# A change to a kernel

A Trainium2 kernel in Tile. Each change is traced through the code before it is run; then its result is given, and at the end why.

## The inputs

From the reference program:

~~~python
D_MODEL = 1024
BATCH = 1
SEQ = 512
DEPTH = 2
SSM_GROUP_CH = 16
SSM_GROUPS = D_MODEL // 32
SSM_WIDTH = SSM_GROUPS * SSM_GROUP_CH
SSM_STATE = 64
DT_MIN = 1e-3
DT_MAX = 1e-1
EIG_CLIP = 1e-4
HEAD_DIM = 64
ATTN_HEADS = D_MODEL // 128
ATTN_WIDTH = ATTN_HEADS * HEAD_DIM
Q_BLOCK = 128
N_IN = SSM_WIDTH + 3 * ATTN_WIDTH + ATTN_HEADS + 2 * D_MODEL
D_FF = ((8 * D_MODEL + 3 * 256 - 1) // (3 * 256)) * 256
N_MOD = 6
RMS_EPS = 1e-6
kernel_name = "hybrid_s5_fox_gated_block"
_drawn_inputs = setup_inputs
def setup_inputs(seed: int = 0) -> dict:
    key = jax.random.key(seed)
    ks = jax.random.split(key, 32)
    f32 = jnp.float32
    nrm = lambda k, shape, s: jax.random.normal(k, shape, f32) * s
    L, D, G, P, H = DEPTH, D_MODEL, SSM_GROUPS, SSM_STATE, SSM_GROUP_CH
    lam_im0 = jnp.pi * jnp.arange(P, dtype=f32)
    return {
        "x": nrm(ks[0], (BATCH, SEQ, D), 1.0),
        "c": nrm(ks[1], (BATCH, D), 1.0),
        "w_ada": nrm(ks[2], (L, D, N_MOD * D), 0.5 * D ** -0.5),
        "b_ada": nrm(ks[3], (L, N_MOD * D), 0.02),
        "g_pre_mix": 1.0 + nrm(ks[4], (L, D), 0.02),
        "g_post_mix": 1.0 + nrm(ks[5], (L, D), 0.02),
        "g_pre_ffn": 1.0 + nrm(ks[6], (L, D), 0.02),
        "g_post_ffn": 1.0 + nrm(ks[7], (L, D), 0.02),
        "w_in": nrm(ks[8], (L, D, N_IN), D ** -0.5),
        "lam_re": -0.5 + nrm(ks[9], (L, G, P), 0.01),
        "lam_im": lam_im0 + nrm(ks[10], (L, G, P), 0.01),
        "log_dt": jax.random.uniform(ks[11], (L, G), f32, math.log(DT_MIN), math.log(DT_MAX)),
        "b_re": nrm(ks[12], (L, G, P, H), (2 * H) ** -0.5),
        "b_im": nrm(ks[13], (L, G, P, H), (2 * H) ** -0.5),
        "c_re": nrm(ks[14], (L, G, H, P), (2 * P) ** -0.5),
        "c_im": nrm(ks[15], (L, G, H, P), (2 * P) ** -0.5),
        "d_skip": nrm(ks[16], (L, SSM_WIDTH), 1.0),
        "w_glu": nrm(ks[17], (L, SSM_WIDTH, SSM_WIDTH), SSM_WIDTH ** -0.5),
        "b_glu": nrm(ks[18], (L, SSM_WIDTH), 0.02),
        "b_f": jax.random.uniform(ks[19], (L, ATTN_HEADS), f32, 1.0, 5.0),
        "w_pa": nrm(ks[20], (L, SSM_WIDTH, D), SSM_WIDTH ** -0.5),
        "w_pb": nrm(ks[21], (L, ATTN_WIDTH, D), ATTN_WIDTH ** -0.5),
        "w_o": nrm(ks[22], (L, D, D), D ** -0.5),
        "w_ffn_gate": nrm(ks[23], (L, D, D_FF), D ** -0.5),
        "w_ffn_up": nrm(ks[24], (L, D, D_FF), D ** -0.5),
        "w_ffn_down": nrm(ks[25], (L, D_FF, D), D_FF ** -0.5),
    }
def setup_inputs(seed=0):
    import zlib
    import numpy as np
    out = dict(_drawn_inputs(seed))
    spreads = {}
    factors = {'g_pre_mix': 5.599,
     'g_post_mix': 6.293,
     'g_pre_ffn': 5.119,
     'g_post_ffn': 6.879,
     'lam_re': 64.0,
     'lam_im': 11.197,
     'log_dt': 15.536,
     'b_re': 20.527,
     'b_im': 20.955,
     'c_re': 20.299,
     'c_im': 18.779,
     'b_glu': 8.0}
    for name, (base, spread) in spreads.items():
        noise = np.random.default_rng([zlib.crc32(name.encode()), seed]).standard_normal(out[name].shape)
        drawn = base * np.exp(spread * noise) if base else spread * noise
        out[name] = __import__('jax').numpy.asarray(drawn.astype(out[name].dtype))
    for name, factor in factors.items():
        out[name] = (out[name] * factor).astype(out[name].dtype)
    return out
~~~

## The kernel

This version passes the check below. Parts that the changes do not touch are left out, as marked.

~~~python
import contextlib
import numpy as np
import concourse.bacc as bacc
import concourse.bass as bass
import concourse.tile as tile
from concourse import mybir
from concourse.bass_utils import run_bass_kernel_spmd
from concourse.masks import make_identity
F32 = mybir.dt.float32
F32R = mybir.dt.float32r
BF16 = mybir.dt.bfloat16
I32 = mybir.dt.int32
AF = mybir.ActivationFunctionType
ALU = mybir.AluOpType
PSUM = bass.MemoryType.PSUM
L, S, D, FF = 2, 512, 1024, 2816
KT = D // 128
FT = FF // 128
H = 8
NP = 16
ROUND = 12582912.0
VB_ADA, VG1, VG2, VG3, VG4, VBG, VBF, VD = 0, 48, 56, 64, 72, 80, 84, 85
NV = 89
class Weave:
    def __init__(self, tc):
        self.tc = tc
        self.t = 0.0
        self.side = []
    def add(self, gen, delay=0.0, lift=0):
        self.side.append([self.t + delay, gen, lift])
    def step(self, e):
        try:
            with self.tc.high_priority(offset=e[2]) if e[2] else contextlib.nullcontext():
                e[0] = self.t + next(e[1])
        except StopIteration:
            self.side.remove(e)
    def poll(self):
        for e in list(self.side):
            if e[0] <= self.t:
                self.step(e)
    def wait(self, cond):
        while not cond():
            e = min(self.side, key=lambda e: e[0])
            self.t = max(self.t, e[0])
            self.step(e)
    def run(self, jobs, look=11.0, ring=3):
        i, ahead, held, got = 0, 0.0, 0, []
        for k, (cost, (_, n), prep, body) in enumerate(jobs):
# ... lines 49 to 58 left out
def trunk(tc, a, out, dbg=None):
    nc = tc.nc
    v, g, sc, te = nc.vector, nc.gpsimd, nc.scalar, nc.tensor
    W = Weave(tc)
    def mm(o, lhsT, rhs, **kw):
        te.matmul(o, lhsT, rhs, **kw)
        n = rhs.free_size()
        if any(kw.get("tile_position", (0, 0))):
            W.t += 0.025
        else:
            W.t += n / 2400 * (1 if rhs.dtype != F32 else 2 if kw.get("is_transpose") else 4)
    with contextlib.ExitStack() as ctx:
        ctx.enter_context(tc.manual_schedule(engines={mybir.EngineType.PE}))
        cp = ctx.enter_context(tc.tile_pool(name="cp", bufs=1))
        wp = ctx.enter_context(tc.tile_pool(name="wp", bufs=2))
        bp = ctx.enter_context(tc.tile_pool(name="bp", bufs=1))
        qp = ctx.enter_context(tc.tile_pool(name="qp", bufs=11))
        tp = ctx.enter_context(tc.tile_pool(name="tp", bufs=4))
        sp = ctx.enter_context(tc.tile_pool(name="sp", bufs=4))
        pg = ctx.enter_context(tc.tile_pool(name="pg", bufs=4, space=PSUM))
        ps = ctx.enter_context(tc.tile_pool(name="ps", bufs=2, space=PSUM))
        def slot(i, dt=F32, name="b", shape=(128, 4, 512)):
            return bp.tile(list(shape), dt, tag=f"slot{i}", name=name)
        def quad(shape=(128, 2, 512), dt=F32, name="p"):
            return qp.tile(list(shape), dt, tag="quad", name=name)
        def tmp(shape=(128, 512), dt=F32, name="t"):
            return tp.tile(list(shape), dt, tag="tmp", name=name)
        def ch(name="c"):
            return tp.tile([128, 2, 256], F32, tag="ch", name=name, bufs=4)
        def half(name="f"):
            return tp.tile([128, 256], F32, tag="half", name=name, bufs=3)
        def gps(name="gp"):
            return pg.tile([128, 512], F32, tag="g", name=name)
        def mps(name="mp"):
            return ps.tile([128, 512], F32, tag="m", name=name)
        def aps(name="ap"):
            return ps.tile([128, 512], F32, tag="s", name=name)
        xT = cp.tile([128, KT, S], F32, name="xT")
        vec = cp.tile([128, L, NV], F32, name="vec")
        lam = cp.tile([128, 3, L * NP], F32, name="lam")
        cc = cp.tile([128, KT], F32, name="cc")
# ... lines 100 to 104 left out
        ident = cp.tile([128, 128], F32, name="ident")
        make_identity(nc, ident)
        ones = cp.tile([128, 32], F32, name="ones")
        g.memset(ones, 1.0)
        eye4 = cp.tile([128, 128], F32, name="eye4")
# ... lines 110 to 112 left out
        cond = cp.tile([128, KT], F32, name="cond")
        sc.activation(cond, cc, AF.Silu)
        mod = cp.tile([128, L, 48], F32, name="mod")
        modg = cp.tile([128, L, 4, 8], F32, name="modg")
        hbg = cp.tile([128, L, 4], F32, name="hbg")
        v.tensor_scalar(hbg, vec[:, :, VBG:VBG + 4], 0.5, None, ALU.mult)
        have = set()
        def derive(l, m, c0, c1):
            sl = mod[:, l, 8 * m + c0:8 * m + c1]
            def gv(at):
                return vec[:, l, at + c0:at + c1]
            if m == 1:
# ... lines 125 to 151 left out
        def ada_later(ns, pace):
            for n in ns:
                l, m = divmod(n, 6)
                for hf in range(2):
                    acc = sp.tile([128, 512], F32, tag="acc", name="acc", bufs=1)
                    for q in range(4):
                        w = wp.tile([128, 1024], F32, tag="wraw", name="aw", bufs=3)
                        nc.sync.dma_start(w, a["w_ada"][n - 2, hf, q])
                        for i in range(2):
                            kt = 2 * q + i
                            wk = w[:, 512 * i:512 * i + 512]
                            if kt == 0:
                                v.tensor_scalar(acc, wk, cond[:, 0:1], None, ALU.mult)
                            else:
                                v.scalar_tensor_tensor(acc, wk, cond[:, kt:kt + 1], acc, ALU.mult, ALU.add)
                        yield pace if q < 3 else pace + 2.0
                    p = aps("adap")
                    av = acc.rearrange("p (m j i) -> p m j i", m=4, j=4)
                    for j in range(4):
                        mm(p[32 * j:32 * j + 32, 0:128], ones, av[:, :, j, :], start=True, stop=True,
                           tile_position=(0, 32 * j))
                    tr = tmp([128, 128], name="adat")
                    v.transpose(tr, p[:, 0:128])
                    c0, c1 = 4 * hf, 4 * hf + 4
                    v.tensor_tensor(mod[:, l, 8 * m + c0:8 * m + c1],
                                    tr.rearrange("p (m r) -> p m r", r=32)[:, :, 0],
                                    vec[:, l, 8 * m + c0:8 * m + c1], ALU.add)
                    derive(l, m, c0, c1)
        def unit(src, n=1024, at=None, lo_eng=None, pin=False):
            raw = wp.tile([128, 1024], F32, tag="wraw", name="wraw", bufs=3)
            nc.sync.dma_start(raw[:, 0:n], src)
            if at is None:
                w = wp.tile([128, 2, 1024], F32R, tag="wpair", name="wpair", bufs=3)
# ... lines 185 to 192 left out
        def at_quads():
            return quad([128, 1024], F32R, "khi"), quad([128, 1024], F32R, "klo")
        def at_slot(i):
            t = slot(i, F32R, "kept", (128, 2, 1024))
            return t[:, 0], t[:, 1]
        ALL = slice(0, 512)
        HALF = (slice(0, 256), slice(256, 512))
        def gemm(p, w, xs, kts, off=0, first=True, last=True, cs=ALL):
            hi, lo = w
            n = len(kts)
            for i, kt in enumerate(kts):
                c = off + 128 * i
                xh, xl = (x[:, cs] for x in xs(kt))
                mm(p[:, cs], hi[:, c:c + 128], xh, start=(first and i == 0), stop=False)
                mm(p[:, cs], hi[:, c:c + 128], xl, start=False, stop=False)
                mm(p[:, cs], lo[:, c:c + 128], xh, start=False, stop=(last and i == n - 1))
                if cs is ALL or i % 2:
                    W.poll()
        def split_x(hi, lo, src):
            sc.copy(hi, src)
            v.tensor_tensor(lo, src, hi.bitcast(F32), ALU.subtract)
        def kpair(ts):
            return lambda kt: (ts[0][kt // 4][:, kt % 4], ts[1][kt // 4][:, kt % 4])
        H_PRIO = [300, 200, 100, 0]
        X_ENG = "vvgg"
        def rms_sums(sqs, n):
# ... lines 219 to 225 left out
            m, y, t1, t2 = (sp.tile([128, nt], F32, tag=x, name=x, bufs=2) for x in ("nm", "ny", "nt", "nu"))
            yi = sp.tile([128, nt], I32, tag="nyi", name="nyi", bufs=2)
# ... lines 228 to 240 left out
        def rms_rows(yf, n):
            y, f = yf
            q = mps("rbp")
            for t in range(n // 128):
                mm(q[:, 128 * t:128 * t + 128], y[:, t:t + 1].to_broadcast([128, 128]), ident,
                   is_transpose=True, start=True, stop=True)
            return q, f
        def rms_bcast(rows, n):
            rb = half("rb") if n == 256 else tmp(name="rb")
            sc.mul(rb, rows[0][:, 0:n], rows[1])
            return rb
        def add_sq(acc, src, k, e=None):
            n = src.shape[-1]
            if k == 0:
                sc.activation(acc, src, AF.Square)
            else:
                t = half("sqt") if n == 256 else tmp(name="sqt")
                sc.activation(t, src, AF.Square)
                (e or g).tensor_tensor(acc, acc, t, ALU.add)
        def new_h(r):
            t = [slot(i, F32R, "h") for i in r]
            return [t[0], t[2]], [t[1], t[3]]
# ... lines 263 to 288 left out
            def __init__(self, r):
                self.r, self.hs, self.made = r, None, [0, 0]
            def ready(self, hf, j=4):
                W.wait(lambda: self.made[hf] >= j)
# ... lines 293 to 338 left out
        def y_tile(l, which, ys, acc, p, m, k, cs):
            gi = 1 if which == 0 else 3
            if which:
                o = ys[m // 4][:, m % 4, cs]
                v.tensor_tensor(o, p[:, cs], o, ALU.add)
                add_sq(acc[:, cs], o, k, v if cs is not ALL else None)
                sc.activation(o, o, AF.Copy, scale=modg[:, l, gi, m:m + 1])
                return
            sc.activation(ys[m // 4][:, m % 4, cs], p[:, cs], AF.Copy, scale=modg[:, l, gi, m:m + 1])
            add_sq(acc[:, cs], p[:, cs], k, v if k > 5 else None)
        def small(name):
            return cp.tile([128, L * NP], F32, name=name)
        bank = []
        def sm():
            t, n = bank
            bank[1] = n + 1
            return t[n % 64 // 32][:, n % 32]
        def TT(x, y, op):
            o = sm()
            v.tensor_tensor(o, x, y, op)
            return o
        def TS(x, s1, op0, s2=None, op1=None):
            o = sm()
            if op1 is None:
                v.tensor_scalar(o, x, s1, None, op0)
            else:
                v.tensor_scalar(o, x, s1, s2, op0, op1)
            return o
        def STT(x, s, y, op0, op1):
            o = sm()
            v.scalar_tensor_tensor(o, x, s, y, op0, op1)
            return o
        def rnd(x, scale):
            k = TS(x, scale, ALU.mult)
            k = TS(k, ROUND, ALU.add)
            return TS(k, ROUND, ALU.subtract)
# ... lines 375 to 388 left out
        def cmul(xr, xi, yr, yi):
            re = TT(TT(xr, yr, ALU.mult), TT(xi, yi, ALU.mult), ALU.subtract)
            im = TT(TT(xr, yi, ALU.mult), TT(xi, yr, ALU.mult), ALU.add)
            return re, im
        def unitize(xr, xi):
            n = TT(TT(xr, xr, ALU.mult), TT(xi, xi, ALU.mult), ALU.add)
            f = TS(n, -0.5, ALU.mult, 1.5, ALU.add)
            return TT(xr, f, ALU.mult), TT(xi, f, ALU.mult)
        rho4 = small("rho4")
        f0 = [small("f0r"), small("f0i")]
        lpw = [cp.tile([128, L * NP, 3], F32, name=f"lpw{i}") for i in range(2)]
        lpn = [cp.tile([128, L * NP, 3], F32, name=f"lpn{i}") for i in range(2)]
        lpd = [cp.tile([128, L * NP, 4], F32, name=f"lpd{i}") for i in range(2)]
        head = cp.tile([128, 2, L * NP, 8], F32, name="head")
        phs = [[small(f"ph{k}{i}") for i in range(2)] for k in range(4)]
        def ssm_small():
            bank[:] = [[quad([128, 32, L * NP], name="bank") for _ in range(2)], 0]
            held = quad([128, 32, L * NP], name="held")
            lre = held[:, 0]
            v.tensor_scalar(lre, lam[:, 0], -1e-4, None, ALU.min)
# ... lines 409 to 428 left out
            v.tensor_copy(e, expf(ar))
            yield
            p = TS(z, 1.0 / 362880, ALU.mult)
            for c in (-1.0 / 5040, 1.0 / 120, -1.0 / 6):
# ... lines 433 to 441 left out
            v.tensor_copy(c1[1], ci)
            yield
            lp = [[lpd[i][:, :, 3 - k] for i in range(2)] for k in range(4)]
            for i in range(2):
# ... lines 446 to 450 left out
            for k in range(3):
                for i in range(2):
                    v.tensor_copy(lpw[i][:, :, k], lp[k][i])
                    v.tensor_scalar(lpn[i][:, :, k], lp[k][i], -1.0, None, ALU.mult)
            yield
            n = TT(TT(lre, lre, ALU.mult), TT(lam[:, 1], lam[:, 1], ALU.mult), ALU.add)
            inv = sm()
# ... lines 458 to 464 left out
            e2 = TT(e, e, ALU.mult)
            v.tensor_tensor(rho4, e2, e2, ALU.mult)
            cr, ci = unitize(*cmul(c1[0], c1[1], c1[0], c1[1]))
            v.memset(head[:, 0, :, 0], 1.0)
            v.memset(head[:, 1, :, 0], 0.0)
            for k in range(7):
                cr, ci = unitize(*cmul(cr, ci, cr, ci))
                if k < 3:
                    rotate(v, head, [cr, ci], 1 << k, L * NP)
                else:
                    v.tensor_copy(phs[k - 3][0], cr)
                    v.tensor_copy(phs[k - 3][1], ci)
        def rotate(e, tab, ph, n, npr):
            sh = [128, 2, npr, n]
            pb = [x.unsqueeze(1).unsqueeze(3).to_broadcast(sh) for x in ph]
            xy = quad([128, 2, 2, npr, n], name="rt")
            x, y = xy[:, 0], xy[:, 1]
            src = tab[:, :, :, 0:n]
            e.tensor_tensor(x, src, pb[0], ALU.mult)
            e.tensor_tensor(y, src, pb[1], ALU.mult)
            e.tensor_tensor(tab[:, 0, :, n:2 * n], x[:, 0], y[:, 1], ALU.subtract)
            e.tensor_tensor(tab[:, 1, :, n:2 * n], x[:, 1], y[:, 0], ALU.add)
        def ssm_quarter(l, q, st):
            ps4 = slice(NP * l + 4 * q, NP * l + 4 * q + 4)
            C = quad([128, 1024], name="C")
            bc = C[:, 0:256].rearrange("p (k a b) -> p k a b", k=4, a=4)
            b0 = C[:, 256:512].rearrange("p (k a g b) -> p k a g b", k=2, a=4, g=2)
            cxy = C[:, 512:768].rearrange("p (i k a b) -> p i k a b", i=2, k=2, a=4)
            cf = C[:, 768:896].rearrange("p (k a b) -> p k a b", k=2, a=4)
            nc.sync.dma_start(bc, a["bc"][:, l, q])
            def halves(tile, k0, k1):
                for h in range(2):
                    yield slice(64 * h, 64 * h + 64), tile[64 * h:64 * h + 64, :, k0:k1, h, :]
            def pmul(e, w, pw, pn, n, re, im, k0):
                sh = [128, 4, n, 16]
                wb = [w[:, i].unsqueeze(2).to_broadcast(sh) for i in range(2)]
                pb = [x[:, ps4].unsqueeze(3).to_broadcast(sh) for x in pw]
                qb = [x[:, ps4].unsqueeze(3).to_broadcast(sh) for x in pn]
                xy = quad([128, 4, 4, n, 16], name="pm")
                e.tensor_tensor(xy[:, 0], wb[0], pb[0], ALU.mult)
                e.tensor_tensor(xy[:, 1], wb[1], pb[1], ALU.mult)
                e.tensor_tensor(xy[:, 2], wb[0], qb[1], ALU.mult)
                e.tensor_tensor(xy[:, 3], wb[1], qb[0], ALU.mult)
                for pr, o in halves(re, k0, k0 + n):
                    e.tensor_tensor(o, xy[pr, 0], xy[pr, 1], ALU.subtract)
                for pr, o in halves(im, k0, k0 + n):
                    e.tensor_tensor(o, xy[pr, 2], xy[pr, 3], ALU.add)
            B = quad([128, 2, 4, 4, 2, 16], name="B")
            g.memset(B, 0.0)
            pmul(g, bc[:, 0:2], lpd, lpd, 4, B[:, 0], B[:, 1], 0)
            v.memset(b0, 0.0)
            for h in range(2):
                pr = slice(64 * h, 64 * h + 64)
                v.tensor_copy(b0[pr, :, :, h, :], bc[pr, 0:2])
            f = [f0[i][:, ps4].unsqueeze(1).unsqueeze(3).to_broadcast([128, 2, 4, 16]) for i in range(2)]
            v.tensor_tensor(cxy[:, 0], bc[:, 2:4], f[0], ALU.mult)
            v.tensor_tensor(cxy[:, 1], bc[:, 2:4], f[1], ALU.mult)
            v.tensor_tensor(cf[:, 0], cxy[:, 0, 0], cxy[:, 1, 1], ALU.subtract)
            v.tensor_tensor(cf[:, 1], cxy[:, 0, 1], cxy[:, 1, 0], ALU.add)
            G = quad([128, 2, 4, 4, 2, 16], name="G")
            g.memset(G, 0.0)
            pmul(v, cf, lpw, lpn, 3, G[:, 0], G[:, 1], 1)
            for h in range(2):
                pr = slice(64 * h, 64 * h + 64)
                v.tensor_copy(G[pr, 0, :, 0, h, :], cf[pr, 0])
                v.tensor_scalar(G[pr, 1, :, 0, h, :], cf[pr, 1], -1.0, None, ALU.mult)
            T = quad([128, 2, 4, 128], name="T")
            g.tensor_copy(T[:, :, :, 0:8], head[:, :, ps4])
            for k in range(4):
                rotate(g, T, [phs[k][i][:, ps4] for i in range(2)], 8 << k, 4)
            yield WAIT["b"][l]
            blt = quad([128, 2, 4, 128], name="blt")
            for i in range(2):
                p = mps("bltp")
                for j in range(4):
                    mm(p[:, 128 * j:128 * j + 128], B[:, i, j].rearrange("p a b c -> p (a b c)"),
                       ident, is_transpose=True, start=True, stop=True)
                sc.copy(blt[:, i].rearrange("p a b -> p (a b)"), p)
            yield WAIT["g"][l]
            M = quad([128, 2, 4, 128], name="M")
            g.memset(M[:, 0], 0.0)
            p = mps("mtp")
            for im in range(2):
                for j in range(4):
                    mm(p[32 * j:32 * j + 32, 0:128], b0[:, im, j].rearrange("p b c -> p (b c)"),
                       G[:, im, j].rearrange("p a b c -> p (a b c)"), start=(im == 0), stop=(im == 1),
                       tile_position=(0, 32 * j))
            row = C[:, 896:1024]
            v.scalar_tensor_tensor(row, eye4, vec[:, l, VD + q:VD + q + 1], p[:, 0:128], ALU.mult, ALU.add)
            for r in range(4):
                for j in range(4):
                    sc.copy(M[32 * r:32 * r + 32, 0, j, 32 * r:128], row[32 * j:32 * j + 32, 0:128 - 32 * r])
            while "U" not in st:
                yield 0.5
            U = st["U"]
            S_ = []
            for i in range(2):
                p = aps("sp")
                for j in range(4):
                    mm(p[:, 128 * j:128 * j + 128], blt[:, i, j], U[:, 4 * q + j], start=True, stop=True)
                S_.append(p)
            tq = [T[:, i].rearrange("p a b -> p (a b)") for i in range(2)]
            w, x = quad(name="w"), quad(name="rx")
            v.tensor_tensor(w[:, 0], S_[0], tq[0], ALU.mult)
            v.tensor_tensor(x[:, 1], S_[0], tq[1], ALU.mult)
            v.tensor_tensor(x[:, 0], S_[1], tq[1], ALU.mult)
            v.tensor_tensor(w[:, 1], S_[1], tq[0], ALU.mult)
            v.tensor_tensor(w[:, 0], w[:, 0], x[:, 0], ALU.add)
            v.tensor_tensor(w[:, 1], w[:, 1], x[:, 1], ALU.subtract)
            for i in range(2):
                for j in range(4):
                    pr = NP * l + 4 * q + j
                    o = w[:, i, 128 * j:128 * j + 128]
                    v.tensor_tensor_scan(o, rho4[:, pr:pr + 1].to_broadcast([128, 128]), o, 0.0,
                                         ALU.mult, ALU.add)
            X, x = quad([128, 2, 4, 128], name="X"), quad([128, 2, 4, 128], name="rx")
            g.memset(X[:, :, :, 0:1], 0.0)
            sv = [w[:, i].rearrange("p (a b) -> p a b", a=4)[:, :, 0:127] for i in range(2)]
            tv = [T[:, i, :, 0:127] for i in range(2)]
            Xs, xs = [X[:, i, :, 1:128] for i in range(2)], [x[:, i, :, 0:127] for i in range(2)]
            v.tensor_tensor(Xs[0], sv[0], tv[0], ALU.mult)
            v.tensor_tensor(xs[0], sv[1], tv[1], ALU.mult)
            v.tensor_tensor(Xs[0], Xs[0], xs[0], ALU.subtract)
            v.tensor_tensor(Xs[1], sv[0], tv[1], ALU.mult)
            v.tensor_tensor(xs[1], sv[1], tv[0], ALU.mult)
            v.tensor_tensor(Xs[1], Xs[1], xs[1], ALU.add)
            if q < 3:
                W.add(ssm_quarter(l, q + 1, st))
            yield WAIT["x"][l]
            p = mps("yp")
            for j in range(4):
                o = p[:, 128 * j:128 * j + 128]
                mm(o, U[:, 4 * q + j], M[:, 0, j], start=True, stop=False)
                for i in range(2):
                    mm(o, X[:, i, j], G[:, i, j].rearrange("p a b c -> p (a b c)"), start=False, stop=(i == 1))
            zn = M[:, 1].rearrange("p j (a b) -> p j a b", a=4)
            sc.activation(zn.rearrange("p j a b -> p a j b"),
                          p.rearrange("p (a j b) -> p a j b", a=4, j=4), AF.Gelu_apprx_tanh)
            yield WAIT["z"][l]
            p = mps("ztp")
            for j in range(4):
                mm(p[:, 128 * j:128 * j + 128], M[:, 1, j], ident, is_transpose=True, start=True, stop=True)
            z = st["z"]
            sc.copy(z[:, q].rearrange("p (c j) -> p j c", j=4), p.rearrange("p (j c) -> p j c", j=4))
            st["nz"] = q + 1
            if (l, q) == (0, 3):
                W.add(ada_later([2, 3, 4], 4.0))
        def u_chunks(st, un, u_slot):
            U = slot(u_slot, name="U", shape=(128, NP, 128))
            for q in range(4):
                p = mps("utp")
                for j in range(4):
                    mm(p[:, 128 * j:128 * j + 128], un[:, 4 * q + j].rearrange("p a b -> p (a b)"),
                       ident, is_transpose=True, start=True, stop=True)
                sc.copy(U[:, 4 * q:4 * q + 4].rearrange("p a b -> p (a b)"), p)
                if q < 3:
                    yield 1.2
            yield 1.5
            st["U"] = U
        jobs = []
        def job(cost, n, prep, body):
            jobs.append((cost, (n, n) if isinstance(n, int) else n, prep, body))
        def tok_part(p, w, hx, q, lhs_cols, ks=(0, 1)):
            for kk in ks:
                kt = 2 * q + kk
                wh, wl = (x[:, 512 * kk:512 * kk + 512] for x in w)
                for t in range(4):
                    xh, xl = (lhs_cols(x, t) for x in hx(kt))
                    mm(p[t], xh, wh, start=(kt == 0), stop=False)
                    mm(p[t], xh, wl, start=False, stop=False)
                    mm(p[t], xl, wh, start=False, stop=(kt == KT - 1))
                    if t % 2:
                        W.poll()
        def tok_jobs(src, st, lhs_cols, evac):
            box = []
            def body(q, w):
                if q == 0:
                    box.extend(gps("tokp") for _ in range(4))
                tok_part(box, w, st["hx"], q, lhs_cols)
                if q == 3:
                    evac(box)
            for q in range(4):
                job(5.2, 1, lambda q=q: unit(src[q]), lambda w, q=q: body(q, w))
        def chunk_cols(x, j):
            return x.rearrange("p (c j) -> p j c", j=4)[:, j]
        def u_done(st, R, p):
            un = slot(R[7], name="un", shape=(128, NP, 4, 32))
            for j in range(4):
                sc.copy(un[:, :, j], p[j].rearrange("p (a b) -> p a b", b=32))
            W.add(u_chunks(st, un, R[8]), 1.0)
        def qk_evac(st, m, p, cs):
            if m < 4:
                sc.activation(st["q"][:, m, cs], p[:, cs], AF.Copy, scale=-0.125)
            else:
                sc.copy(st["k"][:, m - 4, cs], p[:, cs])
        def qk_src(l, m):
            return a["w_q"][l, m] if m < 4 else a["w_k"][l, m - 4]
        def start_ssm(l, R, st):
            st["z"] = slot(R[9], name="z")
            st["nz"] = 0
            W.add(ssm_quarter(l, 0, st), SSMD if l == 0 else 0.0)
        def forget(l, st, fw):
            p = gps("fp")
            for kt in range(KT):
                xh, xl = st["hx"](kt)
                mm(p, fw[:, kt], xh, start=(kt == 0), stop=False)
                mm(p, fw[:, kt], xl, start=False, stop=(kt == KT - 1))
            fa, fb, fc = (tmp([8, 512], name=n) for n in ("fa", "fb", "fc"))
            sc.activation(fb, p[32:40, :], AF.Identity, bias=vec[32:40, l, VBF:VBF + 1])
            v.tensor_tensor(fa, p[0:8, :], fb, ALU.add)
# ... lines 675 to 678 left out
            v.tensor_tensor(fa, fa, fb, ALU.subtract)
            v.tensor_tensor_scan(fc, ones[0:8, 0:1].to_broadcast([8, 512]), fa, 0.0, ALU.mult, ALU.add)
            st["cum"] = tc.dram_tile([8, 512], F32, name=f"cumd{l}")
            nc.sync.dma_start(st["cum"], fc)
        def f_weights(l):
            fraw = sp.tile([128, KT, 8], F32, tag="fraw", name="fraw", bufs=1)
            nc.sync.dma_start(fraw, a["w_f"][l])
            fw = wp.tile([128, KT, 128], F32R, tag="wraw", name="fw", bufs=3)
            g.memset(fw.bitcast(F32), 0.0)
            sc.copy(fw[:, :, 0:8], fraw)
            v.tensor_tensor(fw[:, :, 32:40], fraw, fw[:, :, 0:8].bitcast(F32), ALU.subtract)
            return fw
        def attention(l, st):
# ... lines 692 to 694 left out
            def decay(hp):
                cb = cbs[hp] = [tmp(name="cb") for _ in range(2)]
                for e in range(2):
                    nc.sync.dma_start(cb[e], st["cum"][2 * hp + e:2 * hp + e + 1, :].to_broadcast([128, 512]))
# ... lines 699 to 712 left out
            def scores(hp, i):
# ... lines 714 to 728 left out
                for e in range(2):
                    s = ss[e]
                    mn, rs, rr = (sp.tile([128, 1], F32, tag=t, name=t) for t in ("mn", "rs", "rr"))
# ... lines 732 to 737 left out
            def turn(i, sx):
                n = 128 * (i + 1)
                pt = quad(name="pt")
                for e in range(2):
                    tps = mps("tps")
                    for j in range(i + 1):
                        mm(tps[:, 128 * j:128 * j + 128], sx[:, e, 128 * j:128 * j + 128], ident,
                           is_transpose=True, start=True, stop=True)
                    sc.copy(pt[:, e, 0:n], tps[:, 0:n])
                return pt
            def output(hp, i, pt):
                if i == 3:
                    ah.append(quad(dt=F32R, name="ah"))
                o = gps("ops")
                for j in range(i + 1):
                    for e in range(2):
                        h = 2 * hp + e
                        mm(o[64 * e:64 * e + 64, 0:128], vs[:, j, 64 * h:64 * h + 64],
                           pt[:, e, 128 * j:128 * j + 128], start=(j == 0), stop=(j == i),
                           tile_position=(0, 64 * e))
                cs = slice(128 * i, 128 * i + 128)
                split_x(ah[hp][:, 0, cs], ah[hp][:, 1, cs], o[:, 0:128])
# ... lines 760 to 794 left out
        def mix_jobs(l, R, st, done, nxt):
            def f_job(at):
                if at == FP[l]:
                    job(3.5, 0, lambda: f_weights(l), lambda fw: forget(l, st, fw))
            for m in range(done, 8):
                def body(w, m=m):
                    p = gps("qkp")
                    gemm(p, w, st["hx"], range(KT))
                    qk_evac(st, m, p, ALL)
                job(5.2, 1, lambda m=m: unit(qk_src(l, m)), body)
                f_job(m)
            def v_evac(p):
                st["v"] = slot(R[6], name="v")
                for t in range(4):
                    sc.copy(st["v"][:, t], p[t])
# ... lines 810 to 812 left out
            def ga_body(w, m):
                if m == 0:
                    t = slot(R[7], name="ma")
                    ma.extend(t[:, i] for i in range(4))
                if m >= 4:
                    ma.append(tp.tile([128, 512], F32, tag="ch", name="ma", bufs=4))
                p = gps("gap")
                gemm(p, w, st["hx"], range(KT))
                sc.activation(ma[m], p, AF.Tanh, scale=0.5)
# ... lines 822 to 849 left out
            def pa_body(w, m0):
                for i in range(2):
                    p = gps("pap")
                    gemm(p, w, lambda kt: (yh[kt], yl[kt]), range(4), off=512 * i)
                    o = ma[m0 + i]
                    v.scalar_tensor_tensor(o, o, 1.0, p, ALU.add, ALU.mult)
                if m0 == 6:
                    st["pa"] = True
            sgs = []
            def gb_body(w, m):
                if m % 4 == 0:
                    t = slot(R[8 + m // 4], name="sg")
                    sgs.extend(t[:, i] for i in range(4))
                p = gps("gbp")
                gemm(p, w, st["hx"], range(KT))
                sc.activation(sgs[m], p, AF.Tanh, scale=0.5)
# ... lines 866 to 889 left out
            def wo_end(p, hf, m, k, end):
                y_tile(l, 0, o_st["y"], o_st["acc"], p, m, k, HALF[hf])
                if end:
                    W.add(finish(l, 0, o_st["y"], o_st["acc"], hf, nxt), WAIT["y"][0])
            def wo_four(ws):
                W.wait(lambda: (l, 2) in have)
                o_st["y"] = [slot(R[4 + i], name="y") for i in range(2)]
                o_st["acc"] = tmp(name="sq")
                p = [gps("wop") for _ in range(4)]
                for k0, k1 in ((0, 6), (6, 8)):
                    for m in range(4):
                        o_st[m] = ws[m]
                        gemm(p[m], [x[:, 128 * k0:] for x in ws[m]], kpair(ms), range(k0, k1),
                             first=(k0 == 0), last=(k1 == KT), cs=HALF[0])
                for m in range(4):
                    wo_end(p[m], 0, m, m, False)
            def wo_body(w, hf, m, k, end):
                if hf == 0:
                    o_st[m] = w
                p = gps("wop")
                gemm(p, o_st[m], kpair(ms), range(KT), cs=HALF[hf])
                wo_end(p, hf, m, k, end)
            def wo_unit(m):
                return unit(a["w_o"][l, m], at=at_slot(R[{0: 6, 2: 8, 5: 7, 6: 9}[m]]) if m in (0, 2, 5, 6) else at_quads(),
                            lo_eng=eng[LO_O[m]])
            job(10.4, 0, lambda: [wo_unit(m) for m in range(4)], wo_four)
            for m in range(4, 8):
                job(2.6, 0, lambda m=m: wo_unit(m), lambda w, m=m: wo_body(w, 0, m, m, m == 7))
            for k, m in enumerate((1, 0, 5, 3, 2, 6, 4, 7)):
                job(2.6, 0, None, lambda _, k=k, m=m: wo_body(None, 1, m, k, k == 7))
        def ffn_jobs(l, R, prev, nxt):
            act = {}
            def hx(kt):
                return kpair(prev.hs)(kt)
            def new_act(f):
                if f == 4 or f >= 16:
                    act[f] = quad(dt=F32R, name="act")
                    return
                n = f if f < 4 else f - 1 if f < 8 else f - 8
                if n % 2 == 0:
                    t = slot(R[n // 2], F32R, "act", (128, 2, 2, 512))
                    act[f], act[f + 1] = t[:, 0], t[:, 1]
            def silu(pa, cs):
                t = tmp([128, cs.stop - cs.start], name="sil")
                sc.activation(t, pa[:, cs], AF.Silu)
                return t
            def joined(f, t, pb, cs):
                t2 = tmp([128, cs.stop - cs.start], name="actf")
                v.tensor_tensor(t2, t, pb[:, cs], ALU.mult)
                split_x(act[f][:, 0, cs], act[f][:, 1, cs], t2)
            kept = {}
            def pair_first(ws, hf):
                cs = HALF[hf]
                if hf == 0:
                    kept[0], kept[1] = ws[0:2], ws[2:4]
                    for f in range(4):
                        new_act(f)
                p = [[gps("gtp"), gps("upp")] for f in range(2)]
                for j in range(4):
                    prev.ready(hf, j + 1)
                    for f in range(2):
                        for i in range(2):
                            kts = range(2 * j, 2 * j + 2)
                            gemm(p[f][i], [x[:, 256 * j:] for x in kept[f][i]], hx, kts, first=(j == 0),
                                 last=(j == 3), cs=cs)
                    W.poll()
                for f in range(2):
                    joined(f, silu(p[f][0], cs), p[f][1], cs)
            def one(f, ws, cs):
                pa = gps("gtp")
                gemm(pa, ws[0], hx, range(KT), cs=cs)
                t = silu(pa, cs)
                pb = gps("upp")
                gemm(pb, ws[1], hx, range(KT), cs=cs)
                joined(f, t, pb, cs)
            def kept_one(f, ws, hf):
                if hf == 0:
                    kept[f] = ws
                    if f == 4:
                        new_act(f)
                one(f, kept[f], HALF[hf])
            def gu(f, at):
                return [unit(a[w][l, f], at=at[i]() if at[i] else None, lo_eng=eng[LO_F[f][i]])
                        for i, w in enumerate(("w_gate", "w_up"))]
            def in_r(i):
                return lambda: at_slot(R[i])
            job(10.4, (1, 0), lambda: gu(0, [at_quads, at_quads]) + gu(1, [at_quads, None]), lambda ws: pair_first(ws, 0))
            job(5.2, (2, 0), lambda: gu(4, [None, None]), lambda ws: kept_one(4, ws, 0))
            job(5.2, 0, lambda: gu(2, [at_quads, at_quads]), lambda ws: kept_one(2, ws, 0))
            job(5.2, 0, lambda: gu(3, [in_r(2), in_r(3)]), lambda ws: kept_one(3, ws, 0))
            job(10.4, (0, 1), None, lambda _: pair_first(None, 1))
            job(5.2, (0, 2), None, lambda _: kept_one(4, None, 1))
            job(5.2, 0, None, lambda _: kept_one(2, None, 1))
            job(5.2, 0, None, lambda _: kept_one(3, None, 1))
            box = {}
            def gate(w, f):
                p = gps("gtp")
                gemm(p, w, hx, range(KT))
                box[f] = silu(p, ALL)
                if f == 6 and l == 0:
                    W.add(ada_later(range(5, 12), 3.6))
            def up(w, f):
                new_act(f)
                p = gps("upp")
                gemm(p, w, hx, range(KT))
                joined(f, box.pop(f), p, ALL)
            d_st = {}
            def ax(kt):
                return act[kt][:, 0], act[kt][:, 1]
            def d_unit(m, k0, k1, at=None):
                return unit(a["w_down"][l, m, :, 128 * k0:128 * k1], 128 * (k1 - k0), at=at)
            def down_first(w, m):
                if m == 0:
                    d_st["y"] = [slot(R[4 + j], name="y") for j in range(2)]
                p = gps("dnp")
                gemm(p, w, ax, range(8))
                sc.copy(d_st["y"][m // 4][:, m % 4], p)
            for f in range(5, FT):
                job(5.2, 1, lambda f=f: unit(a["w_gate"][l, f]), lambda w, f=f: gate(w, f))
                if f == 8:
                    for m in range(KT):
                        job(5.2, 1, lambda m=m: d_unit(m, 0, 8), lambda w, m=m: down_first(w, m))
                job(5.2, 1, lambda f=f: unit(a["w_up"][l, f]), lambda w, f=f: up(w, f))
            cuts = [(8, 15), (15, 22)]
            def down(w, m, i, k, cs):
                if (m, i) == (0, 0):
                    W.wait(lambda: (l, 5) in have)
                    d_st["acc"] = tmp(name="sq")
                if i == 0:
                    box["p"] = gps("dnp")
                k0, k1 = cuts[i]
                gemm(box["p"], w, ax, range(k0, k1), first=(i == 0), last=(i == 1), cs=cs)
                if i == 1:
                    y_tile(l, 1, d_st["y"], d_st["acc"], box["p"], m, k, cs)
# ... lines 1024 to 1027 left out
            def half_down(w, hf, m, i, end):
                if hf == 0:
                    dk[m, i] = w
                down(dk[m, i], m, i, m, HALF[hf])
                if end:
                    W.add(finish(l, 1, d_st["y"], d_st["acc"], hf, nxt), WAIT["y"][1])
            def kept_at(m, i):
                return at_slot(R[2 * m - 2 + i]) if m < 6 else at_quads() if m == 6 else None
            for hf in range(2):
                for m in range(4, KT):
                    for i in range(2):
                        job(2.3, (hf == 0, hf) if m == 7 else 0,
                            None if hf else lambda m=m, i=i: d_unit(m, *cuts[i], at=kept_at(m, i)),
                            lambda w, hf=hf, m=m, i=i: half_down(w, hf, m, i, (m, i) == (7, 1)))
        def first_jobs(l, R, prev, st):
            kept = {}
            def first4(ws, hf):
                cs = HALF[hf]
                if hf == 0:
                    st["q"] = slot(R[4], name="q")
                    for m in range(4):
                        kept[m] = ws[m]
                p = [gps("qkp") for _ in range(4)]
                for j in range(4):
                    prev.ready(hf, j + 1)
                    for m in range(4):
                        gemm(p[m], [x[:, 256 * j:] for x in kept[m]], st["hx"], range(2 * j, 2 * j + 2),
                             first=(j == 0), last=(j == 3), cs=cs)
                for m in range(4):
                    qk_evac(st, m, p[m], cs)
            def body(w, hf, m):
                if (hf, m) == (0, 4):
                    st["k"] = slot(R[5], name="k")
                if hf == 0:
                    kept[m] = w
                p = gps("qkp")
                gemm(p, kept[m], st["hx"], range(KT), cs=HALF[hf])
                qk_evac(st, m, p, HALF[hf])
            def w_unit(m):
                return unit(qk_src(l, m), at=at_slot(R[m]) if m > 5 else None if m == 2 else at_quads(), lo_eng=eng[LO_Q[m]])
            for hf in range(2):
                job(10.4, ((1, 0), (0, 1))[hf], None if hf else lambda: [w_unit(m) for m in range(4)],
# ... lines 1070 to 1073 left out
            tok_jobs(a["w_u"][l], st, chunk_cols, lambda p: u_done(st, R, p))
        WARM = [40, 20, 0, 0, 0]
        SSMQ = [1, 1, 0, 2]
        smalls = ssm_small()
        ACQ = 0
        FP = [3, 34]
        ORD = [0, 0, 0]
        eng = {"g": g, "v": v}
        LO_F = ["gv", "gv", "gg", "gg", "vv"]
        LO_O = "vgvgvvvg"
        LO_Q = "gggggggg"
        NXT = 0
        SSMD = 25.0
        w_next = None
        WAIT = {"h": (8.0, 8.0), "y": (2.0, 2.0), "f": (8.0, 8.0), "b": (13.0, 14.0), "g": (2.0, 2.0), "x": (13.0, 13.0),
                "z": (5.0, 6.0), "s": (4.2, 4.2), "t": (5.0, 5.6), "o": (2.6, 2.6), "m": (3.0, 3.0), "n": (2.5, 2.5)}
        R = list(range(10))
        st = {}
        def warm(n):
            if n:
                p = mps("warm")
                for _ in range(n):
                    mm(p[:, 0:128], ident, ident, start=True, stop=True)
        warm(WARM[0])
        acc = [tmp(name="sq") for _ in range(2)]
        for k in range(KT):
            e = k % 2
            t = acc[e] if k < 2 else tmp(name="sqt")
            if e and k < 7:
                v.tensor_tensor(t, xT[:, k], xT[:, k], ALU.mult)
            else:
# ... lines 1105 to 1114 left out
        for q in range(4):
# ... lines 1116 to 1119 left out
            if q < ACQ:
                w = w_next or unit(a["w_u"][0, q], lo_eng=g)
                with tc.issue_after(ic):
                    w_next = unit(a["w_u"][0, q + 1], lo_eng=g)
            else:
                w = w_next or unit(a["w_u"][0, q], lo_eng=g)
                w_next = None
            warm(WARM[q + 1])
            if q < 3 and ORD[q] == 0:
                ada_first(q + 1)
            tok_part(pu, w, st["hx"], q, chunk_cols, (0,))
            if q < 3 and ORD[q] == 1:
                ada_first(q + 1)
            tok_part(pu, w, st["hx"], q, chunk_cols, (1,))
# ... lines 1134 to 1137 left out
        for l in range(L):
# ... lines 1139 to 1146 left out
            R = R[6:10] + R[0:6]
        W.run(jobs)
        W.wait(lambda: not W.side)
def pack(inp):
    f = {k: np.asarray(x) for k, x in inp.items()}
    o = {}
    def tiles(w):
        l, k, m = w.shape
        w = w.reshape(l, k // 128, 128, m // 128, 128).transpose(0, 3, 2, 1, 4)
        return np.ascontiguousarray(w.reshape(l, m // 128, 128, k))
    def pairs(w):
        t = tiles(w)
        l, m, p, k = t.shape
        t = t.reshape(l, m // 2, 2, p, k).transpose(0, 1, 3, 2, 4)
        return np.ascontiguousarray(t.reshape(l, m // 2, p, 2 * k))
    def wide(w):
        w = w.reshape(L, 4, 2, 128, 512).transpose(0, 1, 3, 2, 4)
        return np.ascontiguousarray(w.reshape(L, 4, 128, 1024))
# ... lines 1165 to 1186 left out
    vec = np.zeros((128, L, NV), np.float32)
    def cols(at, w):
        n = w.shape[1] // 128
        vec[:, :, at:at + n] = w.reshape(L, n, 128).transpose(2, 0, 1)
# ... lines 1191 to 1199 left out
    def gs(w):
        w = w.reshape((L, NP, 2, 64) + w.shape[3:])
        w = np.moveaxis(w, (2, 3), (0, 1))
        return w.reshape((128,) + w.shape[2:])
# ... lines 1204 to 1210 left out
def kernel(**inputs):
# ... lines 1212 to 1214 left out
    for name, arr in packed.items():
        arrays[f"in_{name}_dram"] = arr
        args[name] = nc.dram_tensor(f"in_{name}_dram", arr.shape, mybir.dt.from_np(arr.dtype),
                                    kind="ExternalInput").ap()
    out = nc.dram_tensor("out_0_dram", (128, KT, S), F32, kind="ExternalOutput").ap()
# ... lines 1220 to 1225 left out
~~~

## The check

Each version is built for the chip and then run in the instruction-level simulator with its race detector on. The run must end, and the outputs must be finite and agree with the reference within bounds. A version can fail by a data race, a semaphore race, a deadlock, NaN or inf, wrong values, a read of memory that it has not written, or a refusal by the build. The simulator fills memory that was never written with NaN and refuses most reads of bytes that still belong to an earlier tile. Tile gives a tile its slot at its first write; tiles of one tag take their slots in the order in which the code first writes them, while other ready work may be reordered; a deadlock over slots is found when the kernel is built.

## Change 1, to the kernel above

~~~diff
--- before.py
+++ after.py
@@ -484,7 +484,7 @@
             e.tensor_tensor(y, src, pb[1], ALU.mult)
             e.tensor_tensor(tab[:, 0, :, n:2 * n], x[:, 0], y[:, 1], ALU.subtract)
             e.tensor_tensor(tab[:, 1, :, n:2 * n], x[:, 1], y[:, 0], ALU.add)
-        def ssm_quarter(l, q, st):
+        def ssm_consts(l, q):
             ps4 = slice(NP * l + 4 * q, NP * l + 4 * q + 4)
             C = quad([128, 1024], name="C")
             bc = C[:, 0:256].rearrange("p (k a b) -> p k a b", k=4, a=4)
@@ -554,6 +554,30 @@
             for r in range(4):
                 for j in range(4):
                     sc.copy(M[32 * r:32 * r + 32, 0, j, 32 * r:128], row[32 * j:32 * j + 32, 0:128 - 32 * r])
+            sc.copy(M[:, 1], rho4[:, ps4].unsqueeze(2).to_broadcast([128, 4, 128]))
+            g.memset(M[:, 1, :, 0:1], 0.0)
+            return blt, G, T, M
+        saved = []
+        def ssm_ahead(l):
+            for q in range(4):
+                kept = yield from ssm_consts(l, q)
+                at = tc.dram_tile([4, 128, 1024], F32, name=f"ssm{q}")
+                for i, t in enumerate(kept):
+                    g.dma_start(at[i], t.rearrange("p a b c d e -> p (a b c d e)" if i == 1 else "p a b c -> p (a b c)"))
+                saved.append(at); print("saved",q,W.t)
+                yield WAIT["a"]
+        def ssm_load(q):
+            t = [quad([128, 2, 4, 4, 2, 16] if i == 1 else [128, 2, 4, 128], name=n)
+                 for i, n in enumerate(("blt", "G", "T", "M"))]
+            for i in (0, 2, 3, 1):
+                nc.sync.dma_start(t[i].rearrange("p a b c d e -> p (a b c d e)" if i == 1 else "p a b c -> p (a b c)"),
+                                  saved[q][i])
+            return t
+        def ssm_quarter(l, q, st):
+            if l == 0:
+                blt, G, T, M = yield from ssm_consts(l, q)
+            else:
+                blt, G, T, M = st.pop("ssm", None) or ssm_load(q)
             while "U" not in st:
                 yield 0.5
             U = st["U"]
@@ -571,12 +595,11 @@
             v.tensor_tensor(w[:, 1], S_[1], tq[0], ALU.mult)
             v.tensor_tensor(w[:, 0], w[:, 0], x[:, 0], ALU.add)
             v.tensor_tensor(w[:, 1], w[:, 1], x[:, 1], ALU.subtract)
+            rho = M[:, 1].rearrange("p a b -> p (a b)")
             for i in range(2):
-                for j in range(4):
-                    pr = NP * l + 4 * q + j
-                    o = w[:, i, 128 * j:128 * j + 128]
-                    v.tensor_tensor_scan(o, rho4[:, pr:pr + 1].to_broadcast([128, 128]), o, 0.0,
-                                         ALU.mult, ALU.add)
+                v.tensor_tensor_scan(w[:, i], rho, w[:, i], 0.0, ALU.mult, ALU.add)
+            if l and q < 3:
+                st["ssm"] = ssm_load(q + 1)
             X, x = quad([128, 2, 4, 128], name="X"), quad([128, 2, 4, 128], name="rx")
             g.memset(X[:, :, :, 0:1], 0.0)
             sv = [w[:, i].rearrange("p (a b) -> p a b", a=4)[:, :, 0:127] for i in range(2)]
@@ -986,9 +1009,12 @@
                 p = gps("gtp")
                 gemm(p, w, hx, range(KT))
                 box[f] = silu(p, ALL)
+                if f == 5 and l == 0:
+                    W.add(ssm_ahead(1))
                 if f == 6 and l == 0:
                     W.add(ada_later(range(5, 12), 3.6))
             def up(w, f):
+                print("up",l,f,W.t)
                 new_act(f)
                 p = gps("upp")
                 gemm(p, w, hx, range(KT))
@@ -1086,7 +1112,8 @@
         SSMD = 25.0
         w_next = None
         WAIT = {"h": (8.0, 8.0), "y": (2.0, 2.0), "f": (8.0, 8.0), "b": (13.0, 14.0), "g": (2.0, 2.0), "x": (13.0, 13.0),
-                "z": (5.0, 6.0), "s": (4.2, 4.2), "t": (5.0, 5.6), "o": (2.6, 2.6), "m": (3.0, 3.0), "n": (2.5, 2.5)}
+                "z": (5.0, 6.0), "s": (4.2, 4.2), "t": (5.0, 5.6), "o": (2.6, 2.6), "m": (3.0, 3.0), "n": (2.5, 2.5),
+                "a": 4.0}
         R = list(range(10))
         st = {}
         def warm(n):
~~~

### Trace

1. Hunks in order.
 - `ssm_quarter` is split. `ssm_consts(l, q)` keeps the C, B, G, T, blt, M work (tag "quad", `bufs=11`).
 - `ssm_consts` also fills `M[:, 1]` with rho4 and zeroes its column 0 of each block.
 - `ssm_ahead` computes layer 1's constants and stores them to four DRAM tiles `[4,128,1024]`. `ssm_load` reads back four quads.
 - `ssm_quarter` for l=1 uses loaded tiles, and so has no "b" or "g" yield before the U loop.
 - Eight scans of 128 become two of 512. `st["ssm"] = ssm_load(q + 1)` comes before X.
 - `gate` at f=5, l=0 adds `ssm_ahead(1)`. There are two prints, and `"a": 4.0` in WAIT.

2. Is the longer scan equivalent? `M[:, 1]` is [128,4,128], and the copy source `rho4[:, ps4].unsqueeze(2).to_broadcast([128, 4, 128])` has the same shape. `g.memset(M[:, 1, :, 0:1], 0.0)` puts zero at elements 0, 128, 256 and 384. There the state becomes 0 * state + data = data, which is what a fresh scan with initial 0.0 gave. `w[:, i]` and `rho` are both [128,512] in SBUF, legal on VectorE. The values are unchanged.

3. Is `M[:, 1]` overwritten too early? `zn = M[:, 1]...` is written by the Gelu after yp, while both scans read rho earlier. They access the same tile, so tracked dependencies order them. The ScalarE copy and GpSimd memset of `M[:, 1]` also overlap in a tracked tile. GpSimd touches SBUF only. Closed.

4. Are the stored tiles fully written and shaped right? blt gets both i halves, four blocks each. G gets `g.memset(G, 0.0)`. T holds columns 0:8, then doublings 8<<k for k=0..3 up to 128. M[:, 0] gets its memset, and M[:, 1] is full. G has 2*4*4*2*16 = 1024 elements and the others 2*4*128 = 1024. `at[i]` is [128,1024], and index 1 is G in both the return tuple and the name list. The load order (0, 2, 3, 1) only changes first-write order. No unwritten byte is found.

5. Is `saved[q]` filled before layer 1 reads it? `ssm_ahead(1)` starts at f=5 and each quarter yields 14 + 2 + 4 = 20, about 80 µs in all. Layer 0 still has f=5..21 at about 10.4 each plus eight down jobs of 5.2, well over 200 µs. The list is full in time. The DRAM tiles are Tile's, so the read waits for the write.

6. Does `ssm_ahead` crowd the quads in layer 0? The kept weights of f=0..2 use ten quads, whose last reads are in jobs before f=5. `act[4]` holds one; `act[16]` onwards come long after the 80 µs. C, B, G, T, blt and M with their temporaries then share ten slots, and the temporaries are released by VectorE or GpSimd work that needs no later quad. No cycle is seen there.

7. What paces the layer 1 quarters now? Formerly quarter q+1 passed `yield WAIT["b"][l]` (14.0) and `yield WAIT["g"][l]` (2.0) before its S matmuls, so quarter q reached "yp" after `WAIT["x"]` = 13.0, ahead of them. For l=1 both yields are gone. `W.add(ssm_quarter(l, q + 1, st))` has delay 0 and `poll` steps any entry with `e[0] <= self.t`. Once U exists, quarter 1 therefore runs at the next poll down to its own "x" yield, and quarters 2 and 3 likewise.

8. Does quarter 3's S come before quarter 0's yp in code order? One quarter's S is eight fp32 matmuls of N=128, adding 8 * 128 * 4 / 2400 = 1.7 to `W.t`. Polls come roughly every 0.6 in a full gemm, about 1.3 in `tok_part`. Quarters 1, 2 and 3 are all emitted within about 9 units of quarter 0's yield, below 13. PE is under `tc.manual_schedule`, so its stream is S0, S1, S2, S3, then yp0. The question becomes whether eleven quads suffice up to S3.

9. Slots by hand, in tag order, other users taken as zero.
 - load0 takes 4. S0 frees blt0. w0 and rx0 enter; rx0 is freed after the adds.
 - load1 adds 4, and X0 and x0' enter. Live: T0, M0, G0, w0, four of quarter 1, X0, x0' = 10. After the products T0, w0 and x0' go: M0, G0, X0, blt1, T1, M1, G1 = 7.
 - S1 frees blt1 (6). w1 and rx1 make 8, and after the adds rx1 goes (7).
 - load2 adds blt2, T2, M2, G2 = 11.

10. Can X1 and x1' enter? S2 can run: it needs blt2, U and the two "s" banks that w1's products released. That frees blt2, and X1 takes its slot. Live now: M0, G0, X0, T1, M1, G1, w1, T2, M2, G2, X1 = 11. The next tile is x1', first written by `v.tensor_tensor(xs[0], sv[1], tv[1], ALU.mult)`, and it has no slot.

11. Which of the eleven could be released?
 - T1 and w1 are read by the x1' products, which wait on x1'.
 - M1, G1 and X1 need yp1. T2, M2 and G2 need later quarter 2 work, starting with w2, which follows x1' in the tag.
 - G0 and X0 need yp0, and M0 needs ztp, later still.
 - yp0 stands behind S3 on PE. S3 reads blt3 from load3, and load3's first writes follow x1', w2 and rx2.

 So x1' waits for yp0, yp0 for S3, S3 for blt3, and blt3 for x1'. The ring is closed.

12. Could reordering break it? Non-PE work may move, but the first writes of tag "quad" keep code order and PE keeps its own. Any other live quad only tightens the count. Where `start_ssm` and attention are called is left out; an earlier start merely leaves load0 waiting for U, and the burst follows U. Steps 7 to 11 use printed lines only.

13. Was the old version spared? It emitted yp of quarter q at 13, before the S of quarter q+1 at 16 or later, so G, M and X of only one earlier quarter were held. The removed yields carried that ordering.

14. Weighing: the scan rewrite, DRAM round trip, shapes and coverage all hold. The one fault is the slot cycle in layer 1's burst, and it depends on no race of timing on the chip. The forecast is that the build finds a deadlock over the "quad" slots. The remaining doubt is the exact release behaviour and the unseen call sites.

Verdict before the run: it deadlocks (chance of passing: 7 in 100).

### Result

The version deadlocked.

~~~text
DeadlockException: Deadlock detected!
Tile wpair_8951 (needed by I-8952, InstTensorCopy from kernel.py::187) is waiting for a slot of tag 'wpair' (without tag= or offset=, a tile's tag is its name) of pool 'wp' (bufs=3); all of that tag's slots are held by wpair_8627, wpair_8685, wpair_8854.
Tile rx_8772 (needed by I-8775, InstTensorTensor from kernel.py::609) is waiting for a slot of tag 'quad' of pool 'qp' (bufs=11); all of that tag's slots are held by G_8498, G_8721, G_8764, M_8500, M_8723, M_8766, T_8722, T_8765, X_8728, X_8771, w_8753.
Tile wraw_9058 (needed by I-9059, InstDMACopy from kernel.py::182) is waiting for a slot of tag 'wraw' (without tag= or offset=, a tile's tag is its name) of pool 'wp' (bufs=3); all of that tag's slots are held by wraw_8949, wraw_8995, wraw_9027.
If the tiles on a line above must be live at the same time, raise bufs= for their tag or give some of them another tag.
  line 1247, in kernel: with tile.TileContext(nc) as tc:
~~~

## Trying a fix

Step 11 found it: rx_8772 is its x1', and the eleven holders of tag quad are its list. The wpair and wraw lines likely follow from the stalled PE. Layer 1 needs its 16.0 back between load and S; loading after x1' also spares four slots.

~~~diff
--- before.py
+++ after.py
@@ -578,5 +578,6 @@
                 blt, G, T, M = yield from ssm_consts(l, q)
             else:
-                blt, G, T, M = st.pop("ssm", None) or ssm_load(q)
+                blt, G, T, M = ssm_load(q)
+                yield WAIT["b"][l] + WAIT["g"][l]
             while "U" not in st:
                 yield 0.5
@@ -599,6 +600,4 @@
             for i in range(2):
                 v.tensor_tensor_scan(w[:, i], rho, w[:, i], 0.0, ALU.mult, ALU.add)
-            if l and q < 3:
-                st["ssm"] = ssm_load(q + 1)
             X, x = quad([128, 2, 4, 128], name="X"), quad([128, 2, 4, 128], name="rx")
             g.memset(X[:, :, :, 0:1], 0.0)
~~~

The yp of quarter q, due at 13.0, again precedes the S of quarter q+1, due at 16.0 or later. After the x products at most M of the older quarter, M, G and X remain; four loaded tiles make eight of eleven. The former code held as many there. The remaining risk is attention, which also draws quads in lines partly left out, and faults that the deadlock hid in the DRAM round trip. Chance of passing: 83 in 100.

The patched version passed the check.

The pass confirms that the cycle is gone and that the DRAM round trip and the long scans hold in the check; the patched version was not run on a chip. The patch cures the fault but gives up the load before X and the quick burst. "needs its 16.0 back" is too strong: a delay on `W.add(ssm_quarter(l, q + 1, st))` is another place. Neither hunk was tested alone.

## Why change 1 failed

The check's text and the code decide the case: tiles of one tag are first written in code order, and `tc.manual_schedule` fixes PE order as well. A tile's wait for a slot therefore never ends when every slot of its tag is held and each holder's last use needs that tile or a later one of the tag, directly or through work that must come before it. Before the change, the "b" and "g" yields protected layer 1: the yp of each quarter came before the next quarter's S.

On a chip. The build stops while the instructions are being ordered, so no program exists and nothing reaches a chip.

The trace in hindsight. The forecast was right, and by the real cause; steps 7 to 11 decided it.

One slip, in step 8: "within about 9 units of quarter 0's yield, below 13". `e[0] = self.t + next(e[1])` reads `self.t` before the step, so the 13 counts from before S0's 1.7, leaving about 11.3 after the yield. Nine still fits.

The other counts recompute: 1.7 per S, ten kept quads, and 7, 11, 11 live slots. Step 12 left the call sites of `start_ssm` and attention open; the message shows that the cycle closes with them, and the patched version passed with them. The runs showed no second fault.

To carry over. When yields are removed from generators that feed a fixed PE order, replay which quarter's matmuls now come first. Then count the live tiles of the shared tag at each first write. Where all its slots are held, check that at least one holder's last use can run without the waiting tile or a later tile of that tag.
